# A change to a kernel

A Trainium2 kernel in raw Bass. Each change is traced through the code before it is run; then its result is given, and at the end why.

## The inputs

From the reference program:

~~~python
D_MODEL = 1024
BATCH = 1
SEQ = 1024
DEPTH = 1
DEC_BATCH = 1
DEC_SEQ = 32
PAST_LEN = 256
CHUNK = 64
HEAD_DIM = 64
N_HEADS_FOX = D_MODEL // (2 * HEAD_DIM)
N_HEADS_SWA = D_MODEL // (2 * HEAD_DIM)
N_KV_SWA = 2
GQA_GROUP = N_HEADS_SWA // N_KV_SWA
WINDOW = 128
WIN_CHUNKS = WINDOW // CHUNK
BAND = (WIN_CHUNKS + 1) * CHUNK
Q_BLOCK = 128
NUM_BUCKETS = 32
MAX_DISTANCE = 128
D_FOX = N_HEADS_FOX * HEAD_DIM
D_SWA_Q = N_HEADS_SWA * HEAD_DIM
D_SWA_KV = N_KV_SWA * HEAD_DIM
D_MIX = D_FOX + D_SWA_Q
N_IN = 3 * D_FOX + N_HEADS_FOX + D_SWA_Q + 2 * D_SWA_KV
SPLIT_POINTS = (D_FOX, 2 * D_FOX, 3 * D_FOX, 3 * D_FOX + N_HEADS_FOX,
                3 * D_FOX + N_HEADS_FOX + D_SWA_Q,
                3 * D_FOX + N_HEADS_FOX + D_SWA_Q + D_SWA_KV)
D_FF = -(-8 * D_MODEL // (3 * 256)) * 256
ATTN_SCALE = HEAD_DIM ** -0.5
RMS_EPS = 1e-6
FORGET_BIAS_MEAN = 2.0
NEG_INF = -1e30
kernel_name = "hymba_fox_swa_streaming_step"
_drawn_inputs = setup_inputs
def setup_inputs(seed: int = 0) -> dict:
    key = jax.random.key(seed)
    ks = jax.random.split(key, 20)
    nrm = lambda k, shape, scale: jax.random.normal(k, shape, jnp.float32) * scale
    swa_len = min(WINDOW, PAST_LEN)
    return {
        "x_prompt": nrm(ks[0], (BATCH, SEQ, D_MODEL), 1.0),
        "x_sample": nrm(ks[1], (DEC_BATCH, DEC_SEQ, D_MODEL), 1.0),
        "cache_fox_k": nrm(ks[2], (DEPTH, DEC_BATCH, PAST_LEN, N_HEADS_FOX, HEAD_DIM), 1.0),
        "cache_fox_v": nrm(ks[3], (DEPTH, DEC_BATCH, PAST_LEN, N_HEADS_FOX, HEAD_DIM), 1.0),
        "cache_fox_logf": jax.nn.log_sigmoid(FORGET_BIAS_MEAN + nrm(ks[4], (DEPTH, DEC_BATCH, PAST_LEN, N_HEADS_FOX), 1.0)),
        "cache_swa_k": nrm(ks[5], (DEPTH, DEC_BATCH, swa_len, N_KV_SWA, HEAD_DIM), 1.0),
        "cache_swa_v": nrm(ks[6], (DEPTH, DEC_BATCH, swa_len, N_KV_SWA, HEAD_DIM), 1.0),
        "rel_bias": nrm(ks[7], (NUM_BUCKETS, N_HEADS_SWA), 0.5),
        "g_attn": 1.0 + nrm(ks[8], (DEPTH, D_MODEL), 0.02),
        "w_in": nrm(ks[9], (DEPTH, D_MODEL, N_IN), D_MODEL ** -0.5),
        "b_forget": FORGET_BIAS_MEAN + nrm(ks[10], (DEPTH, N_HEADS_FOX), 0.1),
        "sinks": nrm(ks[11], (DEPTH, N_HEADS_SWA), 0.5),
        "g_out_a": 1.0 + nrm(ks[12], (DEPTH, D_FOX), 0.02),
        "g_out_b": 1.0 + nrm(ks[13], (DEPTH, D_SWA_Q), 0.02),
        "w_out": nrm(ks[14], (DEPTH, D_MIX, D_MODEL), D_MIX ** -0.5),
        "g_ffn": 1.0 + nrm(ks[15], (DEPTH, D_MODEL), 0.02),
        "w_gate": nrm(ks[16], (DEPTH, D_MODEL, D_FF), D_MODEL ** -0.5),
        "w_up": nrm(ks[17], (DEPTH, D_MODEL, D_FF), D_MODEL ** -0.5),
        "w_down": nrm(ks[18], (DEPTH, D_FF, D_MODEL), D_FF ** -0.5),
        "g_final": 1.0 + nrm(ks[19], (D_MODEL,), 0.02),
    }
def setup_inputs(seed=0):
    import zlib
    import numpy as np
    out = dict(_drawn_inputs(seed))
    spreads = {}
    factors = {'sinks': 8.0, 'g_out_a': 5.353, 'g_out_b': 5.293, 'g_ffn': 5.109, 'g_final': 2.833}
    for name, (base, spread) in spreads.items():
        noise = np.random.default_rng([zlib.crc32(name.encode()), seed]).standard_normal(out[name].shape)
        drawn = base * np.exp(spread * noise) if base else spread * noise
        out[name] = __import__('jax').numpy.asarray(drawn.astype(out[name].dtype))
    for name, factor in factors.items():
        out[name] = (out[name] * factor).astype(out[name].dtype)
    return out
~~~

## The kernel

This version passes the check below. Parts that the changes do not touch are left out, as marked.

~~~python
import numpy as np
from contextlib import ExitStack
import concourse.bass as bass
from concourse import mybir
F32 = mybir.dt.float32
F32R = mybir.dt.float32r
BF16 = mybir.dt.bfloat16
ALU = mybir.AluOpType
ACT = mybir.ActivationFunctionType
P = 128
D = 1024
KB = D // P
SEQ = 1024
DEC = 32
TOK = SEQ + DEC
TILES = 9
PAST = 256
WIN = 128
HD = 64
NH = 8
PAIRS = NH // 2
FF = 2816
FFQ = FF // (2 * P)
Y_SET = 4 * 9
CHUNKS = ((0, 384), (384, 384), (768, 288))
SCALE = HD ** -0.5
EPS = 1e-6
BIG = 1e30
NBUCKET = 32
BAND = 384
COL_K, COL_V, COL_F, COL_QB = 512, 1024, 1536, 1544
COL_KB, COL_VB = COL_QB + 512, COL_QB + 640
CW_WIDTH = SEQ + DEC + PAST
CHAIN = 14
def rows_of(t):
    return P if t < TILES - 1 else DEC
W_SK, W_SV, W_SQ = 0, 1, 2
def w_fox(i, x):
    return 6 + 3 * i + x
NW = 6 + 3 * PAIRS
SPLIT_F = 0
SPLIT_OUT = 1 + NW
SPLIT_FFN = SPLIT_OUT + KB
WU = [(half, t) for half in range(2) for t in range(TILES)]
NWU = len(WU)
def w_blocks(t):
    if t == 0:
        return [(0, P, 0, 1)]
    if t < TILES - 1:
        return [((t - 1) * P, P, t - 1, 0), (t * P, P, t, 1)]
    return [(TOK, P, 9, 0), (SEQ, DEC, 8, 1)]
WB0 = [sum(len(w_blocks(t)) for _, t in WU[:u]) for u in range(NWU + 1)]
FCH = ((0, 512), (512, 512), (SEQ, DEC))
def make_fox():
    units = []
    for c in range(2):
        for b in range(4 * c + 4):
            q0 = max(512 * c, b * P)
            units.append((c, b, b * P, P, q0, 512 * c + 512 - q0, b >= 4 * c, b == 0, b == 4 * c + 3))
    units.append((2, 9, TOK, P, SEQ, DEC, False, True, False))
    units.append((2, 10, TOK + P, P, SEQ, DEC, False, False, False))
    units.append((2, 8, SEQ, DEC, SEQ, DEC, True, False, True))
    return units
FU = make_fox()
NFU = len(FU)
NX = PAIRS * NFU
SEGS = [(t, 0, (t + 1) * P, t * P, True) for t in range(4)]
for _t in range(4, 8):
    SEGS += [(_t, 0, 512, None, False), (_t, 512, (_t + 1) * P - 512, _t * P - 512, True)]
SEGS.append((8, SEQ, DEC + PAST, 0, True))
NSEG = len(SEGS)
LEAD = 9
def seg_at(v):
    k = v + LEAD
    return (k // NFU, k % NFU) if 0 <= k < PAIRS * NFU and k % NFU < NSEG else None
def f_tiles(c):
    return range(4 * c, 4 * c + 4) if c < 2 else (8,)
def has_lo(w):
    return w == W_SK or W_SQ <= w < 6 or (w >= 6 and w % 3 < 2)
def lo_done(x):
    return sum(has_lo(y // 3) for y in range(x + 1))
FILL_W = {s: n for s, n in enumerate((5, 5, 5, 5, 6, 6, 6, 5, 5, 5, 5, 5, 5, 5, 5, 6, 6, 6, 6, 6))}
FILL_X = {v: 5 for v in range(-LEAD, 0)}
# ... lines 84 to 98 stand in the diff
    def add(place, kind, *args):
        at.setdefault(place, []).append((kind, args))
    def task(place, kind, *args):
        n = len(tasks)
        tasks.append((kind, args))
        if place[0] == "x" and place[1] < 0:
            b = 5 - next((bs[0] for _, bs in reversed(held) if bs[0] > 1), 3)
        else:
            b = 1 - next((bs[-1] for _, bs in reversed(held) if bs[-1] <= 1), 1)
        held.append((("task", n), (b,)))
        add(place, "task", n)
    def minima(place, kind, *args):
        held.append(((kind, *args), (0, 1)))
        add(place, kind, *args)
    def project(place, steps):
        while steps and fill[0] < 8 * 3 * NW:
            x, k = divmod(fill[0], 8)
            n = min(steps, 8 - k)
            add(place, "fill", x, k, k + n)
            fill[0] += n
            steps -= n
            if k + n == 8:
                done[x] = place
    def out_project(place, steps):
        while steps:
            at_, k = divmod(out_fill[0], 4)
            n = min(steps, 4 - k)
            add(place, "op", at_ // 2, at_ % 2, k, k + n)
            out_fill[0] += n
            steps -= n
    def rows_turned(place, until):
        while rows_b[0] < until and out_fill[0] >= 8 * (rows_b[0] - 1):
            task(place, "tb", rows_b[0])
            rows_b[0] += 1
    project(("pre", 0), 8)
    project(("pre", 1), 16)
    project(("pre", 2), 8)
    for t in (7, 8):
        task(("pre", 2), "sk", t)
    project(("pre", 2), 16)
    task(("pre", 2), "ck")
    project(("pre", 2), 24)
    for a in ((0, 4), (4, 4), (8, 1)):
        task(("pre", 3), "sv", *a)
    project(("pre", 3), 8)
    minima(("pre", 3), "mw", 0)
    project(("pre", 3), 8)
    for tbl in range(2):
        for kv in range(2):
            task(("pre", 3), "bias", tbl, kv)
    minima(("pre", 3), "mw", 1)
    project(("pre", 3), 8)
    task(("pre", 3), "amw", 0)
    task(("pre", 3), "negc")
    pending = []
    def turned(place):
        i, kind, t0, count = pending[0]
        x = 3 * w_fox(i, 0 if kind == "fk" else 2) + (t0 + count - 1) // 3
        if x in done and done[x][:2] != place[:2]:
            task(place, kind, i, t0, count)
            pending.pop(0)
            return True
        return False
    turns = [(i, kind, *a) for i in range(PAIRS) for kind in ("fk", "fv") for a in ((0, 4), (4, 4), (8, 1))]
    pending += turns[:3]
    keyed = 1
    for s in range(NWU + 2):
        if s + 2 < NWU:
            minima(("w", s, 1), "mw", s + 2)
        project(("w", s, 2), FILL_W[s] - 2)
        if s >= 2:
            task(("w", s, 3), "otw", s - 2)
        if s + 1 < NWU:
            task(("w", s, 3), "amw", s + 1)
        project(("w", s, 3), 2)
        if pending:
            turned(("w", s, 3))
    assert not pending
    for v in range(-LEAD, NX + 2):
        j, i = v % NFU, v // NFU
        for i_, at_, part_, a_ in VALUES_AT:
# ... lines 180 to 187 left out
        project(("x", v, 2), FILL_X.get(v, 0))
        out_project(("x", v, 2), FILL_O.get(v, 0))
        if v >= 2 and j in (1, 5, 13):
            for h in range(2):
                task(("x", v, 3), "otx", (v - 2) // NFU, {5: 0, 13: 1, 1: 2}[j], h)
        if j == 1 and 1 < v < NX - NFU:
# ... lines 194 to 197 left out
        if j == NFU - 4 and v < NX - NFU:
            task(("x", v, 3), "amx", i + 1, 0)
        if j == 5 and 0 <= v < NX:
            task(("x", v, 3), "amx", i, 2)
        for i_, at_, part_, a_ in VALUES_AT:
            if at_ == v and part_ == 3:
                task(("x", v, part_), "fv", i_, *a_)
        if v > NX - NFU:
            rows_turned(("x", v, 3), min(v - (NX - NFU), TILES + 1))
        if j == 3 and 0 <= v < NX:
# ... lines 208 to 213 left out
T_OF = {(_kind, *_a): _n for _n, (_kind, _a) in enumerate(TASKS)}
BANK_OF, BEFORE = {}, {}
for _k, (_item, _banks) in enumerate(HELD):
# ... lines 217 to 242 left out
STORES = [n for n, (kind, a) in enumerate(TASKS) if kind in ("sk", "fk", "fv") or (kind == "sv" and a[0] >= 4)]
# ... lines 244 to 249 left out
for _n in range(NW):
    W_SLOT0[_n % 3] += 2 if W_SQ <= _n < 6 else 1
    RAW_IN.append(W_SLOT0[_n % 3])
def raw_in_out(k):
    return W_SLOT0[k % 3] + k // 3 + 1
RAW_FFN = tuple(raw_in_out(k) for k in (6, 7, 5))
# ... lines 256 to 258 left out
def build(nc, x_p, x_s, ck_fox, cv_fox, cl_fox, ck_swa, cv_swa, rel_bias, g_attn, w_in, b_forget, sinks,
# ... lines 260 to 274 left out
    with ExitStack() as ctx:
# ... lines 276 to 282 left out
        def many(name, n, shape, dt):
            return tuple((f"{name}{k}", shape, dt) for k in range(n))
# ... lines 285 to 436 left out
        def _(pe):
# ... lines 438 to 462 left out
            def task(n):
# ... lines 464 to 502 left out
                elif kind == "amx":
                    i, c = a
                    pe.wait_ge(S["x_tm"], 2 * (fox_chunk(i, c) + 1))
                    for x, t in enumerate(f_tiles(c)):
# ... lines 507 to 526 left out
                else:
                    i, c, h = a
                    pe.wait_ge(S["x_ot"], 2 * fox_chunk(i, c) + h + 1)
                    for x, t in enumerate(f_tiles(c)):
# ... lines 531 to 553 left out
            def window_scores(w):
# ... lines 555 to 560 left out
                for part, (keys, queries) in enumerate(((ks_hi, qw_hi), (ks_hi, qw_lo), (ks_lo, qw_hi))):
# ... lines 562 to 611 left out
            def fox_scores(v):
                i, j = v // NFU, v % NFU
# ... lines 614 to 626 left out
                for part, (keys, queries) in enumerate(((k_hi, q_hi), (k_hi, q_lo), (k_lo, q_hi))):
# ... lines 628 to 643 left out
            def fox_values(v):
                i, j = v // NFU, v % NFU
# ... lines 646 to 743 left out
            for v in range(-LEAD, NX + 2):
                items("x", v, 0)
                if 0 <= v < NX:
# ... lines 747 to 749 left out
                if 1 <= v <= NX:
# ... lines 751 to 794 left out
            pe.wait_ge(S["x_e"], 2 * NX)
            pe.wait_ge(S["x_ttr"], 2 * NSEG * PAIRS)
            pe.wait_ge(S["x_ot"], 2 * 3 * PAIRS)
# ... lines 798 to 803 left out
            def gate_up(q, tail_of_c=False):
                for f in range(2):
                    for w in range(2):
                        x = 2 * f + w
                        pe.wait_ge(S["cw_lo"], at_ffn(q, x))
                        for c, (c0, n) in enumerate(CHUNKS):
# ... lines 810 to 822 left out
            def down(q, par, slots=(4, 5)):
                pe.wait_ge(S["g_lo"], 6 * q + 6)
                pe.wait_ge(S["cw_lo"], at_ffn(q, 5))
                for c, (c0, n) in enumerate(CHUNKS):
# ... lines 827 to 869 left out
        def _(act):
# ... lines 871 to 899 left out
            def chunk_out(x):
# ... lines 901 to 914 left out
                else:
                    i, part = (w - 6) // 3, (w - 6) % 3
                    if c == 0 and part == 0:
                        if i < 2:
                            act.wait_ge(S["w_s"], 2 * WB0[TILES * (i + 1)])
                        else:
                            act.wait_ge(S["x_s"], 2 * NFU * (i - 1))
# ... lines 922 to 931 left out
            def task(n):
# ... lines 933 to 976 left out
                else:
# ... lines 978 to 984 left out
                    if i >= 1:
                        act.wait_ge(S["x_pv"], 2 * (NFU * (i - 1) + {0: 8, 4: 12, 8: NFU}[t0]))
# ... lines 987 to 1025 left out
            def fox_exp(v):
                i, j = v // NFU, v % NFU
# ... lines 1028 to 1040 left out
            def fox_out(v):
                i, c = v // NFU, FU[v % NFU][0]
# ... lines 1043 to 1073 left out
            for c, (c0, n) in enumerate(CHUNKS):
# ... lines 1075 to 1119 left out
            for v in range(-LEAD, NX + 2):
                items("x", v, 0)
                if 0 <= v < NX:
# ... lines 1123 to 1125 left out
                if 1 <= v <= NX and FU[(v - 1) % NFU][8]:
# ... lines 1127 to 1132 left out
                for k in range(KB):
                    if OUT_AT[k] == v:
# ... lines 1135 to 1240 left out
        def _(dve):
# ... lines 1242 to 1498 left out
            for v in range(-LEAD, NX + 2):
# ... lines 1500 to 1512 left out
                for k in range(KB):
                    if OUT_AT[k] == v:
# ... lines 1515 to 1559 left out
            def hidden(q, par, f):
                for c, (c0, n) in enumerate(CHUNKS):
# ... lines 1562 to 1636 left out
        def _(pool):
# ... lines 1638 to 1723 left out
            def fox_lo(v):
                _, _, _, rows, _, n, _, _, _ = FU[v % NFU]
# ... lines 1726 to 1749 left out
            for v in range(-LEAD, NX + 2):
                if 0 <= v < NX:
# ... lines 1752 to 1758 left out
        def _(sp_):
# ... lines 1760 to 1828 left out
            def after_tasks(*place):
                for item, a in plan(*place):
# ... lines 1831 to 1847 left out
                    if kind == "fc" and a[0] + 1 < PAIRS:
                        sp_.wait_ge(S["g_pe"], n + 1)
                        load_fox_cache(a[0] + 1, True)
                    if kind == "fv" and a[1] == 8 and a[0] + 1 < PAIRS:
# ... lines 1852 to 1857 left out
                        dst = o_dram[t * P:t * P + m, 512:D].rearrange("p (k r) -> p k r", k=2)
                        sp_.dma_start(dst[:, :, half * P:(half + 1) * P], og_w[a[0] % 2][0:m].rearrange("p k x d -> p k (x d)"))\
                           .then_inc(S[f"og_w{a[0] % 2}"], 16)
                    if kind == "otx" and a[2] == 1:
                        i, c, _ = a
                        sp_.wait_ge(S["ev_dve"], dve_done(n))
                        q0, count = FCH[c]
                        dst = o_dram[q0:q0 + count, i * P:(i + 1) * P]
                        if c < 2:
                            dst, src = dst.rearrange("(t p) d -> p t d", p=P), og_x[:]
                        else:
                            src = og_x[0:DEC, 0, :]
                        sp_.dma_start(dst, src).then_inc(S["x_og"], 16)
            def load_outputs(t):
                m = rows_of(t)
                sp_.dma_start(out_rows(t), o_dram[t * P:t * P + m, 0:512]).then_inc(S[f"o_in{t}"], 16)
            load_x(0, xt[0], "xin0")
            sp_.dma_start(gains[:, 0:D], spread(g_attn, D)).then_inc(S["gain_in"], 16)
            sp_.dma_start(relb[:], rel_bias).then_inc(S["misc_in"], 16)
            sp_.dma_start(oneh[:], onehot).then_inc(S["misc_in"], 16)
            sp_.dma_start(sink_in, spread(sinks, NH)).then_inc(S["misc_in"], 16)
            with nc.allow_non_contiguous_dma(reason="eight values, one to a partition"):
                sp_.dma_start(bf_col[0:NH], b_forget.rearrange("l n -> n l")).then_inc(S["misc_in"], 16)
            sp_.dma_start(clog[:], cl_fox.rearrange("(n p) h -> p n h", p=P)).then_inc(S["misc_in"], 16)
            load_x(1, xt[1], "xin1")
            load_x(2, xt[2], "xin2")
            sp_.dma_start(win_k[:], ck_swa).then_inc(S["win_in"], 16)
            sp_.dma_start(win_v[:], cv_swa).then_inc(S["win_in"], 16)
            sp_.dma_start(wf_raw[:], w_in_v[:, :, COL_F:COL_F + NH]).then_inc(S["wf_in"], 16)
            for t in range(3, TILES):
                sp_.wait_ge(S["a_xn"], t - 2)
                load_x(t, xt[t % 3], f"xin{t % 3}")
                if t < 6:
                    load_weight(t - 3)
            sp_.wait_ge(S["band_sb"], 1)
            sp_.dma_start(band_dram, band.unsqueeze(1).to_broadcast((NH, P, BAND))).then_inc(S["band_out"], 16)
            sp_.dma_start(sk_s[0:WIN - DEC, :], ck_swa[DEC:WIN, :]).then_inc(S["st_misc"], 16)
            sp_.dma_start(sv_s[0:WIN - DEC, :], cv_swa[DEC:WIN, :]).then_inc(S["st_misc"], 16)
            sp_.wait_ge(S["band_out"], 16)
            for h in range(NH):
                sp_.dma_start(bias[:, h, :], bass.AP(band_dram.tensor, h * P * BAND + P - 1, [[BAND - 1, P], [1, 2 * P]]))\
                   .then_inc(S["band_in"], 16)
            load_weight(3)
            load_weight(4)
            load_fox_cache(0, True)
            load_fox_cache(0, False)
            after_tasks("pre", 1)
            sp_.wait_ge(S["f_chain"], CHAIN)
            sp_.dma_start(fl_p.rearrange("(t p) h -> p t h", p=P), lft[:, 0:8, :]).then_inc(S["st_misc"], 16)
            sp_.dma_start(fl_s, lft[0:DEC, 8, :]).then_inc(S["st_misc"], 16)
            after_tasks("pre", 2)
            sp_.wait_ge(S["f_c"], 3)
            sp_.dma_start(c_dram, crow).then_inc(S["c_out"], 16)
            after_tasks("pre", 3)
            sp_.wait_ge(S["c_out"], 16)
            sp_.wait_ge(S["g_pe"], T_OF["negc",] + 1)
            with nc.allow_non_contiguous_dma(reason="the gains of the rows of a weight, one to a partition"):
                for n, g in enumerate((g_out_a, g_out_b)):
                    sp_.dma_start(gw_col[:, 4 * n:4 * n + 4], g.rearrange("l (k p) -> p (l k)", p=P))\
                       .then_inc(S["gw_in"], 16)
            sp_.dma_start(gains[:, 0:D], spread(g_ffn, D)).then_inc(S["gain_in"], 16)
            for s in range(NWU + 2):
                for part in range(5):
                    after_tasks("w", s, part)
                if s == NWU - 1:
                    load_decays(0)
            for v in range(-LEAD, NX + 2):
                for part in range(5):
                    after_tasks("x", v, part)
                if v % NFU == 4 and 0 <= v < NX - NFU:
                    load_decays(v // NFU + 1)
                for k in range(3, KB):
                    if OUT_AT[k - 3] == v:
                        load_out_weight(k)
                if v == -8:
                    sp_.wait_ge(S["og_w0"], 16 * TILES)
                    sp_.wait_ge(S["og_w1"], 16 * TILES)
                    sp_.wait_ge(S["w_pv"], 2 * NWU)
                    load_rows_b(0)
                    load_rows_b(1)
# ... lines 1938 to 1944 stand in the diff
                if v == NX:
                    sp_.wait_ge(S["x_pv"], 2 * NX)
                    sp_.wait_ge(S["x_og"], 16 * (3 * PAIRS - 1))
                    for t in range(4, 8):
                        load_outputs(t)
                if v == NX - NFU + 6:
                    sp_.wait_ge(S["x_og"], 16 * (3 * PAIRS - 2))
                    for t in range(4):
                        load_outputs(t)
            sp_.wait_ge(S["x_og"], 16 * 3 * PAIRS)
            load_outputs(8)
            sp_.wait_ge(S["g_pe"], T_OF["fv", PAIRS - 1, 8, 1] + 1)
            for t in range(TILES):
                m = rows_of(t)
                if t >= 2:
                    sp_.wait_ge(S["c_xn2"], t - 1)
                    sp_.wait_ge(S["c_t2"], 2 * (t - 1))
                else:
                    sp_.wait_ge(S[f"x1_out{1 - t}"], 16 * (4 + t))
                    sp_.wait_ge(S[f"x1_out{t}"], 16)
                sp_.dma_start(xc[t % 2][0:m], x1_dram[t * P:t * P + m, :]).then_inc(S[f"c_xin{t % 2}"], 16)
                if t == 2:
                    load_w(0, w_gate_v[:, :, 0:P], SPLIT_OUT + 7)
                    load_w(1, w_up_v[:, :, 0:P], SPLIT_FFN)
            def ffn_load(q, x, wait=None):
                r = (0, 1, 2, 0, 1, 2)[x]
                if x >= 4:
                    src = w_down[some((2 * q + x - 4) * P, P), :].rearrange("p (k m) -> p k m", k=KB)
                else:
                    src = (w_gate_v, w_up_v)[x % 2][:, :, some((2 * q + x // 2) * P, P)]
                load_w(r, src, at_ffn(q, x) - 3 if wait is None else wait)
            sp_.wait_ge(S["c_t3"], 2 * TILES)
            ffn_load(0, 2)
            ffn_load(0, 3)
            sp_.wait_ge(S["g_pe"], T_OF["amx", PAIRS - 1, 2] + 1)
            sp_.wait_ge(S["x_og"], 16 * 3 * PAIRS)
            sp_.dma_start(gains[:, D:2 * D], g_final.partition_broadcast(P)).then_inc(S["g_final_in"], 16)
            ffn_load(1, 0, SPLIT_FFN + 4)
            for x in range(1, 4):
                ffn_load(1, x)
            for i in range((FFQ - 3) // 2):
                for half in range(2):
                    q = 2 * i + 1 + half
                    for x in (4, 5):
                        ffn_load(q - 1, x)
                    for x in range(4):
                        ffn_load(q + 1, x)
            for x in (4, 5):
                ffn_load(FFQ - 3, x)
            for x in range(4):
                ffn_load(FFQ - 1, x)
            for x in (4, 5):
                ffn_load(FFQ - 2, x)
            for x in (4, 5):
                ffn_load(FFQ - 1, x, at_ffn(FFQ - 1, x) - 2)
            for t in range(TILES):
                m = rows_of(t)
                sp_.wait_ge(S["e_y"], t + 1)
                dst = y_p[t * P:(t + 1) * P, :] if t < 8 else y_s
                sp_.dma_start(dst, y_out[t % 2][0:m]).then_inc(S[f"st_y{t % 2}"], 16)
            sp_.wait_ge(S["st_y0"], 16 * 5)
            sp_.wait_ge(S["st_y1"], 16 * 4)
            sp_.wait_ge(S["st_misc"], 64)
            for n in range(2):
                sp_.wait_ge(S[f"st{n}"], 8 * len(STORES))
            sp_.wait_ge(S["og_w0"], 16 * TILES)
            sp_.wait_ge(S["og_w1"], 16 * TILES)
            sp_.wait_ge(S["x_og"], 16 * 3 * PAIRS)
_INS = ("x_prompt", "x_sample", "cache_fox_k", "cache_fox_v", "cache_fox_logf", "cache_swa_k", "cache_swa_v",
        "rel_bias", "g_attn", "w_in", "b_forget", "sinks", "g_out_a", "g_out_b", "w_out", "g_ffn", "w_gate",
        "w_up", "w_down", "g_final")
_OUTS = ((1, SEQ, D), (1, DEC, D), (1, 1, SEQ, NH, HD), (1, 1, SEQ, NH, HD), (1, 1, SEQ, NH),
         (1, 1, WIN, 2, HD), (1, 1, WIN, 2, HD), (1, 1, DEC, NH, HD), (1, 1, DEC, NH, HD), (1, 1, DEC, NH),
         (1, 1, WIN, 2, HD), (1, 1, WIN, 2, HD))
def bucket_onehot():
    table = np.zeros((NBUCKET, BAND), np.float32)
    half = NBUCKET // 2
    exact = half // 2
    for at in range(BAND - 1):
        rel = at - 255
# ... lines 2025 to 2032 left out
def kernel(**inputs):
# ... lines 2034 to 2042 left out
    for i, shape in enumerate(_OUTS):
# ... lines 2044 to 2046 left out
    return tuple(r.results[0][f"out_{i}"] for i in range(len(_OUTS)))
~~~

## The check

Each version is built for the chip and then run in the instruction-level simulator with its race detector on. The run must end, and the outputs must be finite and agree with the reference within bounds. A version can fail by a data race, a semaphore race, a deadlock, NaN or inf, wrong values, a read of memory that it has not written, or a refusal by the build. The simulator fills memory that was never written with NaN and refuses most reads of bytes that still belong to an earlier tile. The race detector takes semaphore waits and drains, with what follows from them, as order. Queue order serves between TensorE's matmuls and transposes, except in the row-tile case below; on another engine it does not order a compute instruction's write after an earlier compute instruction's read, whatever the distance. It also counts as data races, when nothing orders them, two engines on one PSUM bank and 32-partition quadrant, reads included; two matmuls from different row tiles of one tiling mode into one bank and quadrant; and two Pool instructions in which different Q7 cores both read or both write the same 16 partitions, the cores being counted from each operand's start partition. A wait on an engine's compute instruction covers its earlier compute instructions. Most reads of SBUF or PSUM bytes last written under another tensor's name are refused, padding included.

## Change 1, to the kernel above

~~~diff
--- before.py
+++ after.py
@@ -84,15 +84,17 @@
 FILL_X.update(enumerate((3, 2, 3, 2, 3, 3, 3, 3, 3, 2, 3, 2, 3, 2, 2)))
 for _i in range(1, PAIRS - 1):
     FILL_X.update((NFU * _i + _j, _n) for _j, _n in enumerate((5, 5, 5, 6, 6, 5, 4, 4, 4, 4, 4, 5, 5, 5, 5)))
-FILL_O = {v: 5 for v in range(NX - 12, NX)}
+FILL_X.update((NX - NFU - 15 + _j, _n) for _j, _n in enumerate((5, 5, 6, 6, 5, 5, 4, 4, 4, 4, 4, 4, 4, 4, 2, 3, 3)))
+FILL_O = {v: 5 + (v >= NX - 5) for v in range(NX - 11, NX)}
 FILL_O.update({NX: 6, NX + 1: 6})
 OUT_K = (4, 5, 6, 7, 0, 1, 2, 3)
-OUT_AT = tuple(NX - NFU + n for n in (0, 1, 2, 2, 5, 6, 7, 8))
+OUT_AT = tuple(NX - NFU + n for n in (1, 2, 3, 3, 6, 7, 8, 9))
 SQ_AT = {v: tuple(range(2 * (v + 7), min(2 * (v + 7) + 2, TILES))) for v in range(-7, -2)}
 ROOT_AT = -2
 VALUES_AT = [(0, 2 - LEAD, 3, (0, 4)), (0, 3 - LEAD, 3, (4, 4)), (0, 4 - LEAD, 0, (8, 1))]
 for _i in range(1, PAIRS):
-    VALUES_AT += [(_i, NFU * _i - 2, 3, (0, 4)), (_i, NFU * _i, 3, (4, 4)), (_i, NFU * _i + 1, 0, (8, 1))]
+    _late = 2 * (_i == PAIRS - 1)
+    VALUES_AT += [(_i, NFU * _i - 2, 3, (0, 4)), (_i, NFU * _i + _late, 3, (4, 4)), (_i, NFU * _i + _late + 1, 0, (8, 1))]
 def make_schedule():
     at, tasks, held, done = {}, [], [], {}
     fill, out_fill, rows_b = [0], [0], [0]
@@ -1938,7 +1940,7 @@
                 for t in SQ_AT.get(v, ()):
                     sp_.wait_ge(S["b_sq"], t + 1)
                     load_rows_b(t + 2)
-                if v == NX - NFU:
+                if v == NX - NFU + 1:
                     sp_.wait_ge(S["pr_pe"], 3 * NW)
                     load_x(0, xb[0], "xb_in0")
                     load_x(1, xb[1], "xb_in1")
~~~

### Trace

1. The hunks, in order.
 - `FILL_X.update(...)` replaces the projection counts for v = 30..46. It touches the projection bank and `pr_pe`.
 - `FILL_O` starts at `NX - 11`, with 6 steps from `NX - 5`. It touches the output projection and, through `rows_turned`, the `tb` places.
 - `OUT_AT` moves one unit later, which touches the out-weight splits and the raw slots.
 - `VALUES_AT` moves two turns of pair 3 by two units, which touches task numbers and banks.
 - SP loads `xb[0]` and `xb[1]` at `NX - NFU + 1`.

2. Constants: `make_fox` gives 4 + 8 + 3 = 15 units, so NFU = 15, NX = 60 and NX - NFU = 45. NW = 18, so `project` must issue 8*3*18 = 432 steps.

3. Do the counts still sum to 432? "pre" gives 96, `FILL_W` 108, v = -9..-1 gives 45, v = 0..14 gives 39, and v = 15..29 gives 72. The new list has 17 entries: 32 + 32 + 8 = 72. The total is 432, so no chunk is left short. It closes.

4. Completion times for pair 3 (chunks 45..53). The cumulative counts from v = 30 are 5, 10, 16, 22, 27, 32, 36, 40, 44, 48, 52, 56, 60, 64, 66, 69, 72. Chunk 45 ends at 31, 46 at 32 (was 33), 47 at 34, 48 at 35, 49 at 37, 50 at 39, 51 at 41, 52 at 43 and 53 at 46 (was 44).

5. Can chunk 46 at v = 32 overwrite something live? `act.wait_ge(S["x_s"], 2 * NFU * (i - 1))` holds pair 3's first chunk for 60, the scores through v = 29, and chunk 46 follows on the same queue. Pair 2's last value turns stand at v = 30 and at v = 31 part 0, both earlier. The remaining waits in `chunk_out` are left out.

6. Do pair 3's segments get their queries? `seg_at` puts them at v = 36..48. Tile 0 at v = 36 needs chunk 48 (v = 35), tile 3 at 39 needs 49 (37), and tile 6 at 44 needs 50 (39). Those three ends are unchanged. It closes.

7. Value turns. (0, 4) at v = 43 part 3 needs chunk 52. Its last step is at v = 43 part 2, because 64 is reached exactly there, as it was passed there before. (4, 4) needs chunk 53, which ends at v = 46 part 2. `_late` = 2 puts the turn at 47 part 3, and (8, 1) at 48 part 0. Left at 45, the turn would have waited on a chunk PE had not issued; the shift removes that.

8. Are the late values in time? Block 4 of chunk 1 is j = 8, v = 53, and block 8 is j = 14, v = 59. Turns at 47 and 48 precede both. ACT's wait for t0 = 4 is 2*(30 + 12) = 84, met by `fox_values` of units up to 41, so no cycle. For t0 = 8 it is 2*(30 + 15) = 90, units through 44, also issued before v = 48.

9. Output projection total: 55 for v = 49..59, plus 5 for v = 55..59, plus 12, is 72 = 9*2*4. The cumulative count is 5, 10, 15, 20, 25, 30, 36, 42, 48, 54, 60, 66, 72, so the state at v = 59 is the old one.

10. Does `tb` precede its tile? With `out_fill >= 8 * (rows_b - 1)`, `tb` 0 is at 46, 1 at 47, 2 at 50, 3 at 52, 4 at 53, 5 at 55, 6 at 56, 7 at 57 and 8 at 59. Tile 3 opens at 53 part 2, tile 5 at 56, tile 7 at 59 and tile 8 at 60. Each comes after its `tb`, and each `tb` comes after the tile two before it has finished. It closes.

11. Out weights: splits at 46, 47, 48, 48 cover OUT_K 4..7, before the first `op` at 49. The rest are at 51..54. SP's `OUT_AT[k - 3] == v` follows the same tuple.

12. Riskiest point: the first split at v = 46 now shares its unit with the projection's end, where one unit used to separate them. Could a wait for `pr_pe` = 54 close a cycle? PE's three steps at 46 part 2 need weight 17 and old activations, while scores and values there need exponentials of earlier units. No printed line makes them depend on the split. The split's own waits are left out.

13. SP at v = 46 waits `pr_pe >= 3 * NW` before `load_x(0, xb[0])`. At the old place, v = 45, SP would have stalled but not raced. Tile 0's `op` is at v = 49, so the load is placed ahead.

14. Task numbers and banks come from `task`'s alternation over `held`, and waits use `T_OF`, so the reordering carries into both. `T_OF["fv", PAIRS - 1, 8, 1]` follows the moved task.

15. Forecast: totals, producers and consumers agree, and no fault follows from the printed lines. The riskiest new access is the xb load over finished projection inputs, closed by `sp_.wait_ge(S["pr_pe"], 3 * NW)`. The unseen waits of the first out-weight split leave some doubt. A pass is expected.

Verdict before the run: it passes the check (chance of passing: 77 in 100).

### Result

The version passed the check. It also gave the right result on a Trainium2 chip.

## Why change 1 passed

A near version deadlocked:

~~~text
DeadlockException: Deadlock detected!
simulate(): machine quiescent with 24 timeline(s) still parked — deadlock:
  core 0 I-11980: parked on SemWait { wait: SyncWait { sync_type: semaphore, id: 129, ant_name: Some("pr_pe"), wait_mode: sem_ge_imm, wait_value: Some(49), wait_reg: None }, receive_overhead_ns: 8 }
  core 0 I-13994: parked on SemWait { wait: SyncWait { sync_type: semaphore, id: 165, ant_name: Some("x_m"), wait_mode: sem_ge_imm, wait_value: Some(79), wait_reg: None }, receive_overhead_ns: 7 }
[cut]
~~~

From that version to this one:

~~~diff
--- before.py
+++ after.py
@@ -85,5 +85,5 @@
 for _i in range(1, PAIRS - 1):
     FILL_X.update((NFU * _i + _j, _n) for _j, _n in enumerate((5, 5, 5, 6, 6, 5, 4, 4, 4, 4, 4, 5, 5, 5, 5)))
-FILL_X.update((NX - NFU - 15 + _j, _n) for _j, _n in enumerate((5, 5, 5, 5, 5, 5, 4, 4, 4, 4, 4, 4, 5, 5, 2, 3, 3)))
+FILL_X.update((NX - NFU - 15 + _j, _n) for _j, _n in enumerate((5, 5, 6, 6, 5, 5, 4, 4, 4, 4, 4, 4, 4, 4, 2, 3, 3)))
 FILL_O = {v: 5 + (v >= NX - 5) for v in range(NX - 11, NX)}
 FILL_O.update({NX: 6, NX + 1: 6})
~~~

The version holds because the new `FILL_X` row for pair 3 still ends each query chunk before the segments that need it. `seg_at` puts pair 3's first segment at k = 45, so v = 36. It needs the first query chunk, `3 * w_fox(3, 1)` = 48. The new counts 5, 5, 6, 6, 5, 5 sum to 32 by v = 35, exactly four chunks of eight steps from chunk 45, so chunk 48 ends one unit ahead.

The near version had 5, 5, 5, 5, 5, 5, which is 30 at v = 35. Chunk 48 then ended only at v = 36 part 2, in the unit of that segment. The message fits. `pr_pe` 49 is the completion of chunk 48. `x_m` 79 is one past 2 * 13 * 3 = 78, so it is likely the first segment of pair 3, if `x_m` counts two per segment as the final wait on `x_ttr` does. The exact cycle is likely that the segment's operand waits for a chunk whose last steps stand later on the in-order PE queue. The waits that close it are not printed.

The deciding rule comes from the code and the message: a consumer must not precede, on PE's queue, the matmuls it waits for. The chip run was also right.

The trace in hindsight. Step 6 decided it: it matched the segments at v = 36, 39 and 44 with chunks 48, 49 and 50, ending at 35, 37 and 39. It did not remark that chunk 48 meets its limit with no step to spare (32 of 32), which is what the near version lost. The sums 432 and 72, the `tb` places and the waits 60, 84 and 90 recount. Steps 5 and 12 rested on left-out waits, and step 14 on left-out bank code; the result settles the doubt about the first split at v = 46. The deadlock in step 7 of a turn left at 45 and the stall in step 13 of an SP load at 45 are not run.

To carry over. When per-unit counts of interleaved matmul work are redistributed, keep the total and also recompute the unit in which each chunk ends, comparing it with the first unit on the same queue whose work needs that chunk.
